# A change to a kernel

A Trainium2 kernel in raw Bass. Each change is traced through the code before it is run; then its result is given, and at the end why.

## The inputs

From the reference program:

~~~python
D_MODEL = 1024
BATCH = 1
SEQ = 128
DEPTH = 1
DEC_BATCH = 1
DEC_SEQ = 1024
PAST_LEN = 128
GRID_W = 64
MIX_W = D_MODEL
GLA_WIDTH = 512
GLA_HEADS = 4
GLA_DK = 64
GLA_DV = 128
GLA_LORA = 16
GLA_GATE_NORM = 16.0
GLA_CHUNK = 64
SWA_WIDTH = 512
SWA_HEAD_DIM = 64
SWA_HEADS = 8
SWA_KV_HEADS = 2
SWA_GROUP = 4
WINDOW = 128
ATTN_BLOCK = 128
ROPE_BASE = 10000.0
N_EXPERTS = 64
TOP_K = 8
N_EXPERT_GROUPS = 8
TOPK_GROUPS = 4
EXPERT_FF = 128
SHARED_FF = 256
ROUTED_SCALE = 2.5
EPS = 1e-6
IN_SIZES = (256, 256, 512, 512, 32, 512, 128, 128)
IN_COLS = 2336
kernel_name = "hybrid_gla_swa_moe_diffusion_step"
_drawn_inputs = setup_inputs
def setup_inputs(seed: int = 0) -> dict:
    key = jax.random.key(seed)
    ks = jax.random.split(key, 32)
    L, D = DEPTH, D_MODEL
    def nrm(k, shape, scale):
        return jax.random.normal(k, shape, jnp.float32) * scale
    return {
        "x_prompt": nrm(ks[0], (BATCH, SEQ, D), 1.0),
        "x_sample": nrm(ks[1], (DEC_BATCH, DEC_SEQ, D), 1.0),
        "c": nrm(ks[2], (DEC_BATCH, D), 1.0),
        "cache_swa_k": nrm(ks[3], (DEC_BATCH, L, PAST_LEN, SWA_KV_HEADS, SWA_HEAD_DIM), 1.0),
        "cache_swa_v": nrm(ks[4], (DEC_BATCH, L, PAST_LEN, SWA_KV_HEADS, SWA_HEAD_DIM), 1.0),
        "state_gla_fwd": nrm(ks[5], (DEC_BATCH, L, GLA_HEADS, GLA_DK, GLA_DV), 0.5),
        "state_gla_bwd": nrm(ks[6], (DEC_BATCH, L, GLA_HEADS, GLA_DK, GLA_DV), 0.5),
        "c_ctx": nrm(ks[7], (D,), 1.0),
        "w_ada": nrm(ks[8], (L, D, 6 * D), 0.5 * D ** -0.5),
        "b_ada": nrm(ks[9], (L, 6 * D), 0.02),
        "norm_attn_g": 1.0 + nrm(ks[10], (L, D), 0.05),
        "norm_ffn_g": 1.0 + nrm(ks[11], (L, D), 0.05),
        "w_in": nrm(ks[12], (L, D, IN_COLS), D ** -0.5),
        "gla_wa_f": nrm(ks[13], (L, GLA_LORA, GLA_HEADS * GLA_DK), GLA_LORA ** -0.5),
        "gla_ba_f": nrm(ks[14], (L, GLA_HEADS * GLA_DK), 0.1),
        "gla_wa_b": nrm(ks[15], (L, GLA_LORA, GLA_HEADS * GLA_DK), GLA_LORA ** -0.5),
        "gla_ba_b": nrm(ks[16], (L, GLA_HEADS * GLA_DK), 0.1),
        "gla_norm_g": 1.0 + nrm(ks[17], (L, GLA_DV), 0.05),
        "swa_sink": nrm(ks[18], (L, SWA_HEADS), 0.5),
        "w_out": nrm(ks[19], (L, MIX_W, D), MIX_W ** -0.5),
        "router_w": nrm(ks[20], (L, D, N_EXPERTS), D ** -0.5),
        "router_bias": nrm(ks[21], (L, N_EXPERTS), 0.01),
        "exp_w_gate": nrm(ks[22], (L, N_EXPERTS, D, EXPERT_FF), D ** -0.5),
        "exp_w_up": nrm(ks[23], (L, N_EXPERTS, D, EXPERT_FF), D ** -0.5),
        "exp_w_down": nrm(ks[24], (L, N_EXPERTS, EXPERT_FF, D), EXPERT_FF ** -0.5),
        "sh_w_gate": nrm(ks[25], (L, D, SHARED_FF), D ** -0.5),
        "sh_w_up": nrm(ks[26], (L, D, SHARED_FF), D ** -0.5),
        "sh_w_down": nrm(ks[27], (L, SHARED_FF, D), SHARED_FF ** -0.5),
        "final_norm_g": 1.0 + nrm(ks[28], (D,), 0.05),
    }
def setup_inputs(seed=0):
    import zlib
    import numpy as np
    out = dict(_drawn_inputs(seed))
    spreads = {}
    factors = {'state_gla_fwd': 8.0, 'state_gla_bwd': 8.0, 'gla_norm_g': 2.678, 'swa_sink': 8.0}
    for name, (base, spread) in spreads.items():
        noise = np.random.default_rng([zlib.crc32(name.encode()), seed]).standard_normal(out[name].shape)
        drawn = base * np.exp(spread * noise) if base else spread * noise
        out[name] = jnp.asarray(drawn.astype(out[name].dtype))
    for name, factor in factors.items():
        out[name] = (out[name] * factor).astype(out[name].dtype)
    return out
~~~

## The kernel

This version passes the check below. Parts that the changes do not touch are left out, as marked.

~~~python
from contextlib import ExitStack
import concourse.bass as bass
from concourse import mybir
F32 = mybir.dt.float32
BF16 = mybir.dt.bfloat16
I32 = mybir.dt.int32
ALU = mybir.AluOpType
ACT = mybir.ActivationFunctionType
AX = mybir.AxisListType
P = 128
D = 1024
KD = D // P
NT = 9
T = NT * P
# ... lines 15 to 17 left out
FF = 128
FS = 256
NE = 64
TOPK = 8
# ... lines 22 to 27 left out
def project(nc, dram, keep):
    with ExitStack() as ctx:
        def sb(name, shape, dt=F32):
            return ctx.enter_context(nc.sbuf_tensor(name, shape, dt))
        def sem(name):
            return nc.alloc_semaphore(name)
# ... lines 34 to 50 left out
        ssq = sb("ssq", [P, NT])
        std = sb("std", [P, NT])
        rstd = sb("rstd", [P, NT])
        hT = keep["hT"]
# ... lines 55 to 91 left out
        def source(k):
            kind, _, t = outs[k]
# ... lines 94 to 158 left out
        def _(pe):
# ... lines 160 to 220 left out
            for kk in range(4, len(outs)):
                kind, m, t = outs[kk]
# ... lines 223 to 251 left out
        def _(act):
# ... lines 253 to 286 left out
            def evac(k):
                kind, m, t = outs[k]
# ... lines 289 to 316 left out
        def _(dve):
# ... lines 318 to 370 left out
            def evac(k):
                kind, m, t = outs[k]
# ... lines 373 to 404 left out
def linear_attention(nc, dram, keep):
    with ExitStack() as ctx:
        def sb(name, shape, dt=F32):
            return ctx.enter_context(nc.sbuf_tensor(name, shape, dt))
        def ps(name, shape):
            return ctx.enter_context(nc.psum_tensor(name, shape, F32))
        def sem(name):
            return nc.alloc_semaphore(name)
# ... lines 413 to 419 left out
        FILL = [("vg", half, t) for g in (1, 2) for half in range(2) for t in range(g * G, g * G + G)]
# ... lines 421 to 427 left out
        wab, mask, S0, hT = keep["wab"], keep["gla_mask"], keep["S0"], keep["hT"]
# ... lines 429 to 510 left out
        def _(pe):
            filled = [0]
            def fill(n):
                for k in range(filled[0], min(filled[0] + n, NF)):
                    kind, half, t = FILL[k]
# ... lines 516 to 636 left out
        def _(act):
            nc.scalar.preload_act_table_set("natural_log_exp_and_others")
            steps = [0]
            def step(ins):
                steps[0] += 1
                ins.then_inc(act_step, 1)
                act.wait_ge(act_step, steps[0])
# ... lines 644 to 654 left out
            def factors(u):
# ... lines 656 to 673 left out
                whole, part, sign = (FQI, FKS, -c) if m < 2 else (FKS, FQI, c)
# ... lines 675 to 685 left out
            def keep_fill(upto):
                for k in range(kept[0], min(upto, NF)):
                    kind, half, t = FILL[k]
                    act.wait_ge(fill_done, k + 1)
                    src, cols = fill_bank(k), slice(half * 256, half * 256 + 256)
# ... lines 691 to 752 left out
        def _(dve):
            steps = [0]
            def step(ins):
                steps[0] += 1
                ins.then_inc(dve_step, 1)
                dve.wait_ge(dve_step, steps[0])
# ... lines 759 to 804 left out
            def keep_scores(u):
# ... lines 806 to 809 left out
                sel = mask[:, m // 2, :].unsqueeze(1).to_broadcast([P, 2, P])
# ... lines 811 to 860 left out
def window_attention(nc, dram, keep):
    with ExitStack() as ctx:
        def sb(name, shape, dt=F32):
            return ctx.enter_context(nc.sbuf_tensor(name, shape, dt))
        def ps(name, shape):
            return ctx.enter_context(nc.psum_tensor(name, shape, F32))
        def sem(name):
            return nc.alloc_semaphore(name)
        NH, HD = 8, 64
        ITEMS, RING, FIRST = 8, 3, 16
# ... lines 871 to 925 left out
        def values(slot, g):
            cols = slice(P + g * HD, P + g * HD + HD)
# ... lines 928 to 1154 left out
        def _(dve):
# ... lines 1156 to 1160 left out
            def step(ins):
                steps[0] += 1
                ins.then_inc(step_done, 1)
                dve.wait_ge(step_done, steps[0])
# ... lines 1165 to 1187 left out
            def finish(t):
# ... lines 1189 to 1192 left out
                dve.tensor_tensor(keep["qs"][:, t, :].rearrange("p (h d) -> p h d", d=HD),
                                  ps_o[t % 2][:].rearrange("p (h d) -> p h d", d=HD),
                                  rden[:, t, :].unsqueeze(2).to_broadcast([P, NH, HD]), ALU.mult).then_inc(att_done, 1)
# ... lines 1196 to 1219 left out
HALF = P // 2
NBMAX = 104
TAB = NBMAX + 4
# ... lines 1223 to 1229 stand in the diff
            return ctx.enter_context(nc.sbuf_tensor(name, shape, dt))
        def ps(name, shape):
            return ctx.enter_context(nc.psum_tensor(name, shape, F32))
        def sem(name):
            return nc.alloc_semaphore(name)
        GE = 8
        wf = keep["w"][:].rearrange("p s n -> p (s n)")
        wof = wf[:, KD * T:KD * (T + D)]
# ... lines 1238 to 1243 left out
        h2 = [sb(f"h2_{i}", [P, D]) for i in range(2)]
        ssq = sb("ssq2", [P, NT])
        lnm = sb("lnm2", [P, NT])
        rstd = sb("rstd2", [P, NT])
        rb = sb("rb", [P, NE])
        before = sb("before", [P, GE * GE])
# ... lines 1250 to 1253 left out
        iota = sb("iota", [P, P])
        rcol = sb("route_cols", [P, NT + 4])
        tokp1, spare, shift, blk = rcol[:, 0:NT], rcol[:, NT:NT + 1], rcol[:, NT + 1:NT + 2], rcol[:, NT + 2:NT + 4]
        sc = sb("r_sc", [P, NE])
        sel = sb("r_sel", [P, NE])
# ... lines 1259 to 1261 left out
        cm2 = sb("r_cm2", [P, GE, GE])
        rank = sb("r_rank", [P, GE])
# ... lines 1264 to 1274 stand in the diff
        start = rof[:, 3 * NE:4 * NE]
        ebc = rof[:, 4 * NE:6 * NE].rearrange("p (c e) -> p c e", c=2)
        slot = rof[:, 1024:1024 + NT * NE].rearrange("p (t e) -> p t e", e=NE)
        s8, r8, b8 = (rof[:, 2048 + i * 128:2048 + i * 128 + NT * TOPK].rearrange("p (t k) -> p t k", k=TOPK) for i in range(3))
        s8i, r8i = (rof[:, 2560 + i * 128:2560 + i * 128 + NT * TOPK].bitcast(I32).rearrange("p (t k) -> p t k", k=TOPK) for i in range(2))
        ebf = sb("r_ebf", [P, 2])
# ... lines 1281 to 1289 stand in the diff
        t6 = [mixT[i].rearrange("p j n -> p (j n)") for i in range(2)]
        ps_t = ps("ps_t4", [P, 2, 512])
        ps_o = ps("ps_o4", [P, 2, 512])
        ps_h = ps("ps_h4", [P, 2, 512])
# ... lines 1294 to 1296 left out
        ps_tab = ps_r[:, 64:64 + 2 * TAB].rearrange("p (v b) -> p v b", v=2)
# ... lines 1298 to 1300 left out
        tab_written, first_w, first_x, gi_made = sem("tab_written"), sem("first_w_in"), sem("first_x_in"), sem("first_gi")
# ... lines 1302 to 1305 left out
        r_done, exp_done, h2_out = sem("r_done"), sem("exp4_done"), [sem(f"h2_out{i}") for i in range(2)]
        const_in, wgu_in, wd_in = sem("r_const_in"), sem("wgu_in"), sem("wd_in")
# ... lines 1308 to 1314 stand in the diff
        block = ctx.enter_context(nc.Block())
        @block.sync
        def _(sp):
            for j in range(KD):
                sp.dma_start(wo[:, j, :], dram["w_out"][j * P:(j + 1) * P, :]).then_inc(w_in[j], 16)
            def load_rows(w, s):
                dst = rows[:, w, :, :] if w < 3 else g2rows[:]
                sp.dma_start(dst.rearrange("p c n -> p (c n)"),
                             dram["mod_rows"][0:1, s * 2 * D:(s + 1) * 2 * D].to_broadcast([P, 2 * D])).then_inc(rows_in[w], 16)
            def load_x(t):
                sp.dma_start(keep["x1"][:, t, :], dram["x"](t)).then_inc(x_in[t], 16)
# ... lines 1326 to 1333 left out
            sp.dma_start(rb[:], dram["router_bias"].to_broadcast([P, NE])).then_inc(const_in, 16)
            sp.dma_start(before[:], dram["before"].to_broadcast([P, GE * GE])).then_inc(const_in, 16)
            sp.dma_start(upperf[:], dram["upper"]).then_inc(const_in, 16)
            sp.dma_start(iota[:], dram["iota"].to_broadcast([P, P])).then_inc(const_in, 16)
# ... lines 1338 to 1355 stand in the diff
            def turn_mix(t):
# ... lines 1357 to 1394 left out
            def gate_up(t):
                if t == 0:
                    pe.wait_ge(wgu_in, 32)
                    pe.wait_ge(mixT_act, NT)
                    pe.wait_ge(mixT_dve, NT)
                if t >= 2:
                    pe.wait_ge(h_done, t - 1)
                if t == NT - 1:
                    pe.wait_ge(h2T_act, NT)
                    pe.wait_ge(h2T_dve, NT)
                for j in range(KD):
                    last = pe.matmul(ps_t[:, t % 2, :].rearrange("p (k f) -> p k f", k=2), keep["h2T"][:, j, t * P:(t + 1) * P],
                                     wgu[:, :, j * FS:(j + 1) * FS], start=(j == 0), stop=(j == KD - 1))
                last.then_inc(gu_done, 1)
            def turn_hid(t):
                pe.wait_ge(h_done, t + 1)
                if t >= 1:
                    pe.wait_ge(hT_kept, t)
                for k in range(2):
                    last = pe.transpose(ps_s[:, k * P:(k + 1) * P], h_sh[t % 2][:, k * P:(k + 1) * P], keep["ident"][:])
                last.then_inc(hT_done, 1)
            def down(t):
                pe.wait_ge(hT_kept, t + 1)
# ... lines 1418 to 1420 left out
                elif t < NT - 1:
                    pe.wait_ge(t_done, t)
                else:
                    pe.wait_ge(eb_kept, 1)
                for q in range(2):
# ... lines 1426 to 1432 stand in the diff
                    out = ps_n[t // 8][:, (t % 8) * NE:(t % 8 + 1) * NE]
# ... lines 1434 to 1437 left out
                    last = pe.matmul(ps_n[1][:, NE:2 * NE], ones[:], Mb[:, s, :], start=(s == 0), stop=(s == NT - 1))
# ... lines 1439 to 1445 stand in the diff
                last.then_inc(tab_done, 1)
            turn_mix(0)
            for t in range(NT):
# ... lines 1449 to 1451 left out
                if t >= 2:
# ... lines 1453 to 1460 stand in the diff
            gate_up(2)
# ... lines 1462 to 1465 left out
            gate_up(3)
            for t in range(4, NT):
                turn_hid(t - 2)
                down(t - 3)
                gate_up(t)
                if t == 5:
                    pe.wait_ge(eb_done, 1)
                    for c in range(2):
                        last = pe.matmul(ps_e[:, c, :], ebf[:, c:c + 1], keep["ident"][:], start=True, stop=True)
                    last.then_inc(eb_turned, 1)
# ... lines 1476 to 1484 stand in the diff
        @block.scalar
        def _(act):
# ... lines 1487 to 1492 left out
            def square(t):
                act.wait_ge(x1_done, t + 1)
                act.activation(h2[t % 2][:], keep["x1"][:, t, :], ACT.Square, accum_out=ssq[:, t:t + 1]).then_inc(ssq_done, 1)
                act.wait_ge(ssq_done, t + 1)
                act.activation(lnm[:, t:t + 1], ssq[:, t:t + 1], ACT.Ln, scale=1.0 / D, bias=keep["eps"][:]).then_inc(ln_done, 1)
                act.wait_ge(ln_done, t + 1)
                act.activation(rstd[:, t:t + 1], lnm[:, t:t + 1], ACT.Exp, scale=-0.5).then_inc(rstd_done, 1)
# ... lines 1500 to 1503 left out
            def logit_exp(t):
                act.wait_ge(r_done, t + 1)
                act.activation(gate[:, t, :], ps_r[:, 0:NE], ACT.Exp, scale=-1.0).then_inc(exp_done, 1)
            def silu(t):
# ... lines 1508 to 1510 left out
                act.activation(s_sh[t % 2], ps_t[:, t % 2, 0:FS], ACT.Silu).then_inc(silu_done, 1)
            def keep_hid(t):
                act.wait_ge(hT_done, t + 1)
                if t >= 2:
                    act.wait_ge(down_done, t - 1)
                act.activation(hT_sh[t % 2], ps_s, ACT.Copy).then_inc(hT_kept, 1)
# ... lines 1517 to 1533 left out
            for t in range(3, NT):
                silu(t)
# ... lines 1536 to 1538 left out
        def _(pool):
            pool.wait_ge(rows_in[2], 16)
# ... lines 1541 to 1581 stand in the diff
            steps = [0]
            def step(ins):
                steps[0] += 1
                ins.then_inc(dve_step, 1)
                dve.wait_ge(dve_step, steps[0])
# ... lines 1587 to 1591 left out
            def residual(t):
# ... lines 1593 to 1596 left out
                if t >= 2:
                    dve.wait_ge(h2_out[t % 2], 16 * (t // 2))
                    dve.wait_ge(h2T_done, t - 1)
                dve.tensor_tensor(h2[t % 2][:], ps_o[:].rearrange("p n k -> p (n k)"), rows[:, 0, c, :], ALU.mult).then_inc(gx_done, 1)
                dve.wait_ge(gx_done, t + 1)
                dve.wait_ge(x_in[t], 16)
                dve.tensor_tensor(keep["x1"][:, t, :], keep["x1"][:, t, :], h2[t % 2][:], ALU.add).then_inc(x1_done, 1)
# ... lines 1604 to 1607 left out
                dve.scalar_tensor_tensor(out=h2[t % 2][:], in0=keep["x1"][:, t, :], scalar=rstd[:, t:t + 1],
                                         in1=rows[:, 1, cond_of(t), :], op0=ALU.mult, op1=ALU.mult).then_inc(sc_done, 1)
            def h_half(t):
                dve.wait_ge(h2T_done, t + 1)
                dve.tensor_copy(keep["h2T"][:, 4:8, t * P:(t + 1) * P],
                                ps_h[:, 1, :].rearrange("p (j t) -> p j t", j=4)).then_inc(h2T_dve, 1)
            def pick(t):
                dve.wait_ge(exp_done, t + 1)
                if t == 0:
                    dve.wait_ge(const_in, 80)
# ... lines 1618 to 1638 left out
                sel3 = sel[:].rearrange("p (g e) -> p g e", g=GE)
# ... lines 1640 to 1642 left out
                step(dve.max(best[:], sel[:]))
                step(dve.match_replace(m, best[:], sel[:], -3e38))
# ... lines 1645 to 1659 stand in the diff
                    dve.wait_ge(hT_done, t - 1)
                dve.tensor_tensor(h_sh[t % 2], s_sh[t % 2], ps_t[:, t % 2, FS:2 * FS], ALU.mult).then_inc(h_done, 1)
            def keep_shared(t):
                dve.wait_ge(down_done, t + 1)
                if t == 0:
                    dve.wait_ge(rows_in[3], 16)
                if t >= 2:
                    dve.wait_ge(x_done, t - 1)
                dve.tensor_tensor(t6[t % 2], down_bank(t)[:].rearrange("p n k -> p (n k)"), keep["g2"][:, cond_of(t), :], ALU.mult).then_inc(t_done, 1)
            def slots():
# ... lines 1670 to 1684 left out
                dve.tensor_scalar(b8, s8, -1.0, None, ALU.add)
                step(dve.tensor_scalar(s8i, s8, -1.0, None, ALU.add))
                step(dve.tensor_scalar(r8i, s8i, P - 1, None, ALU.bitwise_and))
                step(dve.tensor_copy(r8, r8i))
                step(dve.tensor_tensor(b8, b8, r8, ALU.subtract))
                step(dve.tensor_scalar(b8, b8, 1.0 / P, None, ALU.mult))
# ... lines 1691 to 1700 stand in the diff
                step(last)
                step(dve.tensor_reduce(ebf[:], ebc, AX.X, ALU.add))
                dve.tensor_scalar(ebf[:], ebf[:], float(NE - 1), None, ALU.min).then_inc(eb_done, 1)
                dve.tensor_scalar(pairs[:], inc[0:1, :], 1.0, None, ALU.add)
                step(dve.tensor_scalar(lasti[:], inc[0:1, NE - 1:NE], 7.0, None, ALU.add))
                dve.tensor_scalar(keep["bend"][:, 0:NE], pairs[:], 1, None, ALU.logical_shift_right)
# ... lines 1707 to 1710 left out
                dve.tensor_copy(keep["bend"][:, NE:NE + 2], lastf[:, 1:3])
# ... lines 1712 to 1714 left out
            def write_table():
# ... lines 1716 to 1726 stand in the diff
                    mix_half(t + 1)
# ... lines 1728 to 1740 left out
            keep_shared(0)
            places(0)
            hidden(3)
            keep_shared(1)
            places(1)
# ... lines 1746 to 1765 stand in the diff
            dram["exp_w_down"].rearrange("(e p) n -> e p n", p=P))
def experts(nc, dram, keep):
    with ExitStack() as ctx:
        def sb(name, shape, dt=F32):
            return ctx.enter_context(nc.sbuf_tensor(name, shape, dt))
        def ps(name, shape):
            return ctx.enter_context(nc.psum_tensor(name, shape, F32))
        def sem(name):
            return nc.alloc_semaphore(name)
        AHEAD = 4
        FOURS = NBMAX // 4
        w = keep["w"]
# ... lines 1778 to 1789 stand in the diff
        ps_g = [ps(f"ps_g5_{i}", [P, 512]) for i in range(2)]
        ps_h = ps("ps_h5", [P, 512])
        ps_y = ps("ps_y5", [P, D])
# ... lines 1793 to 1805 stand in the diff
        w_ready = sem("w_ready")
# ... lines 1807 to 1810 left out
        xT_done, xT_act, xT_dve = sem("xT5_done"), sem("xT5_act"), sem("xT5_dve")
# ... lines 1812 to 1817 stand in the diff
            sem("std7_done"), sem("rstd7_done"), sem("out7_done"))
        stored, all_down = sem("stored"), sem("all_down")
        def fours(eng, body):
            blocks = eng.value_load(keep["bend"][0:1, NE - 1:NE], min_val=NE // 2, max_val=NBMAX)
# ... lines 1822 to 1827 left out
        def first(i):
            return isinstance(i, int)
        def expert_of(eng, b, half):
            return eng.value_load(keep["bexp"][0:1, bass.ds(b * 2 + half, 1)], min_val=0, max_val=NE - 1)
        block = ctx.enter_context(nc.Block())
        @block.sync
        def _(sp):
# ... lines 1835 to 1843 left out
            def replace(o, i, wait=True):
                if wait:
                    last = sp.value_load(keep["bend"][0:1, bass.ds(o * NW + (i - 1), 1)], min_val=0, max_val=NBMAX)
                    sp.wait_ge(down_done, last)
# ... lines 1848 to 1871 left out
            sp.wait_ge(down_done, last + 1)
# ... lines 1873 to 1883 left out
            sp.dma_start(fg, dram["final_g"].to_broadcast([P, D])).then_inc(fg_in, 16)
# ... lines 1885 to 1890 left out
            for t in range(NT):
                sp.wait_ge(out_done, t + 1)
                sp.dma_start(dram["y_out"](t), keep["x1"][:, t, :]).then_inc(stored, 16)
            sp.wait_ge(stored, 16 * NT)
        @block.gpsimd
        def _(pool):
            def gather(k, b):
                pool.tensor_copy(gi[k][:], keep["tab"][:, b, 0:1]).then_inc(gi_done, 1)
                pool.wait_ge(gi_done, b + 1 - X_EARLY)
                pool.sem_inc(passed, 1)
# ... lines 1901 to 1911 stand in the diff
                        pool.wait_ge(y_out[k], i * 16)
                        pool.sem_inc(passed, 1)
                    if not (first(i) and k < 2):
                        pool.wait_ge(y_out[(k + 2) % 4], (i + k // 2) * 16)
                        pool.sem_inc(passed, 1)
                    pool.tensor_copy(si[k][:], keep["tab"][:, b, 1:2]).then_inc(si_done, 1)
# ... lines 1918 to 1925 left out
            for k in range(4):
                pool.wait_ge(x_in[k], before + (16 if k < X_EARLY else 32))
        @block.tensor
        def _(pe):
# ... lines 1930 to 1937 left out
            def down(par, b, slot):
                pe.wait_ge(hT_kept, b + 1)
                pe.wait_ge(own_d_done, b + 1)
                for n in range(2):
                    cols = slice(n * 512, (n + 1) * 512)
                    pe.matmul(ps_y[0:HALF, cols], hT[par][:, 0:HALF], w[:, slot * 3 + 2, cols], start=True, stop=True)
                    last = pe.matmul(ps_y[HALF:P, cols], hT[par][:, HALF:P], own_d[:, cols], start=True, stop=True)
# ... lines 1945 to 1951 stand in the diff
                for k in range(4):
                    b, par = i * 4 + k, k % 2
                    e = expert_of(pe, b, 0)
                    slot = e % NW
                    if not (first(i) and k == 0):
# ... lines 1957 to 1960 left out
                    pe.wait_ge(xT_dve, b + 1)
# ... lines 1962 to 1985 left out
            def add_early(t):
# ... lines 1987 to 1996 stand in the diff
                    pe.wait_ge(sum_in[t % NB][i], 16 * (t // NB + 1))
                    up = pe.matmul(ps_high[t % 3], keep["ident"][:], sums[:, t % NB, i, H:D], start=(i == 1), stop=(i == 3))
                    if i == 3:
                        up.then_inc(high_done, 1)
                    low = pe.matmul(ps_low[t % 3], keep["ident"][:], sums[:, t % NB, i, 0:H], start=False, stop=(i == 3))
                low.then_inc(low_done, 1)
        def move_x(eng, copy, done, half, par, b, wait):
            eng.wait_ge(xT_done, b + 1)
            if wait:
                eng.wait_ge(gu_done, b - 1)
            copy(xT[par][:, half * 512:(half + 1) * 512], ps_x[:, half * 512:(half + 1) * 512]).then_inc(done, 1)
        def move_y(eng, copy, done, half, k, b, n):
            eng.wait_ge(down_done, b + 1)
            if n is not None:
                eng.wait_ge(y_out[k], n)
            copy(y[k][:, half * 512:(half + 1) * 512], ps_y[:, half * 512:(half + 1) * 512]).then_inc(done, 1)
# ... lines 2013 to 2017 left out
        def _(act):
            nc.scalar.preload_act_table_set("silu_and_others")
            def copy(out, in_):
                return act.activation(out, in_, ACT.Copy)
            move_x(act, copy, xT_act, 0, 0, 0, False)
            def own_down(b, wait):
                e = expert_of(act, b, 1)
                act.wait_ge(w_ready, e + 1)
                if wait:
                    act.wait_ge(down_done, b)
                copy(own_d[:], w[:, (e % NW) * 3 + 2, :]).then_inc(own_d_done, 1)
            def body(i):
                for k in range(4):
                    b, par = i * 4 + k, k % 2
# ... lines 2032 to 2045 stand in the diff
            nc.scalar.preload_act_table_set("sqrt_and_others")
            for t in range(NT):
                act.wait_ge(x_done, t + 1)
                if t >= 1:
                    act.wait_ge(ssq_done, t)
                act.activation(junk, keep["x1"][:, t, :], ACT.Square, accum_out=ssq[:, t:t + 1]).then_inc(ssq_done, 1)
                act.wait_ge(ssq_done, t + 1)
# ... lines 2053 to 2076 stand in the diff
            move_y(dve, dve.tensor_copy, y_dve, 1, 3, last, before)
            def pair(t):
# ... lines 2079 to 2082 left out
            def total(t):
                s = sums[:, t % NB, :, H:D]
                g2 = keep["g2"][:, cond_of(t), :]
# ... lines 2086 to 2091 left out
                dve.tensor_tensor(r[t % 2][:, H:D], r[t % 2][:, H:D], g2[:, H:D], ALU.mult).then_inc(g_done, 1)
                dve.wait_ge(g_done, 2 * t + 2)
                dve.tensor_tensor(keep["x1"][:, t, :], keep["x1"][:, t, :], r[t % 2], ALU.add).then_inc(x_done, 1)
            def norm(t):
# ... lines 2096 to 2098 left out
                dve.reciprocal(rstd[:, t:t + 1], std[:, t:t + 1]).then_inc(rstd_done, 1)
                dve.wait_ge(rstd_done, t + 1)
                dve.scalar_tensor_tensor(out=keep["x1"][:, t, :], in0=keep["x1"][:, t, :], scalar=rstd[:, t:t + 1], in1=fg,
                                         op0=ALU.mult, op1=ALU.mult).then_inc(out_done, 1)
# ... lines 2103 to 2111 left out
def program(nc, dram):
    with ExitStack() as ctx:
        def sb(name, shape, dt=F32):
            return ctx.enter_context(nc.sbuf_tensor(name, shape, dt))
        keep = {
            "ident": sb("ident", [P, P]),
            "eps": sb("eps", [P, 1]),
            "vcol": sb("vcol", [P, V_ROWS]),
            "mod": sb("mod", [P, 16, 2]),
            "condT": sb("condT", [P, KD, 2]),
            "fold": sb("fold", [P, 2]),
        }
# ... lines 2124 to 2130 stand in the diff
                build(nc, dram, keep)
        with ExitStack() as mixer:
            def sb(name, shape, dt=F32):
                return mixer.enter_context(nc.sbuf_tensor(name, shape, dt))
            keep["mix"] = sb("mix", [P, 2 * NT * 512])
            keep["gg"] = keep["mix"][:, 0:NT * 512].rearrange("p (t n) -> p t n", n=512)
            keep["qs"] = keep["mix"][:, NT * 512:].rearrange("p (t n) -> p t n", n=512)
            with ExitStack() as inner:
                def sb(name, shape, dt=F32):
                    return inner.enter_context(nc.sbuf_tensor(name, shape, dt))
# ... lines 2141 to 2150 left out
                with nc.sbuf_tensor("hT", [P, KD, T], F32) as hT, nc.sbuf_tensor("late", [P, 2 * KD * 256], F32) as late:
                    keep["hT"], keep["late"] = hT, late
                    keep["late_half"] = lambda half: late[:, half * KD * 256:(half + 1) * KD * 256].rearrange("p (j n) -> p j n", n=256)
                    stage(project)
                    stage(linear_attention)
                stage(window_attention)
# ... lines 2157 to 2165 stand in the diff
                with nc.sbuf_tensor("w_exp", [P, NW * 3, D], F32) as w:
                    keep["w"] = w
                    keep["h2T"] = w[:].rearrange("p s n -> p (s n)")[:, 0:KD * T].rearrange("p (j t) -> p j t", t=T)
                    stage(out_and_route)
                    stage(experts)
def rope_table():
# ... lines 2172 to 2175 left out
    table = np.zeros((8 * P, 2, 2, 2, quarter), np.float32)
# ... lines 2177 to 2182 left out
def route_columns():
    import numpy as np
    slot = np.arange(P)
    cols = [t * P + slot + 1 for t in range(NT)]
# ... lines 2187 to 2223 left out
    dram = {n: nc.dram_tensor("in_" + n, x.shape, mybir.dt.from_np(x.dtype), kind="ExternalInput").ap() for n, x in host.items()}
    dram["x"] = lambda t: dram["xp"] if t == 0 else dram["xs"][(t - 1) * P:t * P, :]
    for n, s in outs:
        dram[n] = nc.dram_tensor("out_" + n, s, F32, kind="ExternalOutput").ap()
# ... lines 2228 to 2232 left out
~~~

## The check

Each version is built for the chip and then run in the instruction-level simulator with its race detector on. The run must end, and the outputs must be finite and agree with the reference within bounds. A version can fail by a data race, a semaphore race, a deadlock, NaN or inf, wrong values, a read of memory that it has not written, or a refusal by the build. The simulator fills memory that was never written with NaN and refuses most reads of bytes that still belong to an earlier tile.

## Change 1, to the kernel above

~~~diff
--- before.py
+++ after.py
@@ -1223,7 +1223,12 @@
 SUM_ROWS = T + P
 NOWHERE = 1 << 20
 NW = 8
-W_EARLY = X_EARLY = 3
+W_EARLY = 3
+X_EARLY = 2
+XW = D + NE
+X_AT = 6 * D
+SMALL_AT = X_AT + 2 * XW
+BEND_AT = SMALL_AT + 6 * FF
 def out_and_route(nc, dram, keep):
     with ExitStack() as ctx:
         def sb(name, shape, dt=F32):
@@ -1264,11 +1269,9 @@
         gm = sb("r_gm", [P, GE])
         best = sb("r_best", [P, TOPK])
         wsum = sb("r_wsum", [P, 1])
-        eq = sb("r_eq", [P, TOPK, NE])
         M = sb("r_M", [P, NT, NE])
         Mb = sb("r_Mb", [P, NT, NE], BF16)
         gate = sb("r_gate", [P, NT, NE])
-        g8 = sb("r_g8", [P, NT, TOPK])
         nbi = rof[:, 0:NE].bitcast(I32)
         nb = rof[:, NE:2 * NE]
         inc = rof[:, 2 * NE:3 * NE]
@@ -1281,9 +1284,10 @@
         lasti = sb("r_lasti", [1, 1], I32)
         pairs = sb("r_pairs", [1, NE], I32)
         lastf = sb("r_lastf", [1, 3])
-        place = [wof[:, i * 1024:(i + 1) * 1024].rearrange("p (k r) -> p k r", r=P) for i in range(2)]
-        entry = [wof[:, 2048 + i * 2048:2048 + i * 2048 + 2 * TOPK * TAB].rearrange("p (k v b) -> p k v b", v=2, b=TAB) for i in range(2)]
+        place = [wof[:, i * 512:(i + 1) * 512].bitcast(BF16).rearrange("p (k r) -> p k r", r=P) for i in range(2)]
+        entry = [wof[:, 2048 + i * 1024:2048 + i * 1024 + TOPK * TAB].bitcast(BF16).rearrange("p (k v b) -> p k v b", v=2, b=TAB) for i in range(2)]
         empty = wof[:, 6144:6144 + TAB]
+        whole = wof[:, 6144 + TAB:6144 + 2 * TAB]
         s_sh, h_sh, hT_sh = ([wof[:, 6400 + (2 * k + i) * FS:6400 + (2 * k + i + 1) * FS] for i in range(2)] for k in range(3))
         wgu = keep["mix"][:, 0:2 * KD * FS].rearrange("p (k n) -> p k n", k=2)
         wd = keep["mix"][:, 2 * KD * FS:2 * KD * FS + 2 * D].rearrange("p (k n) -> p k n", k=2)
@@ -1308,7 +1312,8 @@
         gu_done, silu_done, h_done, hT_done, hT_kept = sem("gu6"), sem("silu6"), sem("h6"), sem("hT6"), sem("hTk6")
         down_done, t_done, x_done = sem("down6"), sem("t6_done"), sem("x6_done")
         m_done, rank_done, eb_done, eb_turned = sem("M_done"), sem("rank_done"), sem("eb_done"), sem("eb_turned")
-        place_done, entry_step, entry_done, tab_done = sem("place_done"), sem("entry_step"), sem("entry_done"), sem("tab_done")
+        place_done, entry_step, tab_done = sem("place_done"), sem("entry_step"), sem("tab_done")
+        gate_done, gate_out = sem("gate_done"), sem("gate_out")
         eb_kept = sem("eb_kept")
         def down_bank(t):
             return ps_h if t == NT - 1 else ps_o
@@ -1338,18 +1343,21 @@
             sp.dma_start(rcol[:], dram["route_cols"]).then_inc(const_in, 16)
             for t in range(NT):
                 sp.wait_ge(h2_done, t + 1)
-                sp.dma_start(dram["h2"][t * P:(t + 1) * P, :], h2[t % 2][:]).then_inc(h2_out[t % 2], 16)
+                sp.dma_start(dram["h2"][t * P:(t + 1) * P, 0:D], h2[t % 2][:]).then_inc(h2_out[t % 2], 16)
                 if t == NT - 3:
                     sp.wait_ge(mixT_done, NT)
                     sp.dma_start(wgu[:, 0, :], dram["sh_w_gate"].rearrange("(p j) f -> p (j f)", j=KD)).then_inc(wgu_in, 16)
                     sp.dma_start(wgu[:, 1, :], dram["sh_w_up"].rearrange("(p j) f -> p (j f)", j=KD)).then_inc(wgu_in, 16)
                     sp.dma_start(wd, dram["sh_w_down"].rearrange("(k p) n -> p k n", p=P)).then_inc(wd_in, 16)
+            sp.wait_ge(gate_done, NT)
+            sp.dma_start(dram["h2"].rearrange("(t p) n -> p t n", p=P)[:, :, D:XW], gate[:]).then_inc(gate_out, 16)
             sp.wait_ge(gu_done, NT)
             for e in range(W_EARLY):
                 for k, w in enumerate(expert_weights(dram)):
                     sp.dma_start(keep["w"][:, 3 * e + k, :], w[e, :, :]).then_inc(first_w, 16)
             sp.wait_ge(h2_out[0], 16 * 5)
             sp.wait_ge(h2_out[1], 16 * 4)
+            sp.wait_ge(gate_out, 16)
             sp.wait_ge(first_w, 48 * W_EARLY)
         @block.tensor
         def _(pe):
@@ -1426,7 +1434,8 @@
                     for k in range(2):
                         last = pe.matmul(down_bank(t)[:, q, :], hT_sh[t % 2][:, k * P:(k + 1) * P],
                                          wd[:, k, q * 512:(q + 1) * 512], start=(k == 0), stop=(k == 1))
-                last.then_inc(down_done, 1)
+                    if t == NT - 1 or q == 1:
+                        last.then_inc(down_done, 1)
             def ranks():
                 pe.wait_ge(m_done, NT)
                 for t in range(NT):
@@ -1439,7 +1448,6 @@
                 last.then_inc(rank_done, 1)
             def table(t):
                 pe.wait_ge(place_done, t + 1)
-                pe.wait_ge(entry_done, t + 1)
                 for k in range(TOPK):
                     last = pe.matmul(ps_tab, place[t % 2][:, k, :], entry[t % 2][:, k, :, :],
                                      start=(t == 0 and k == 0), stop=(t == NT - 1 and k == TOPK - 1))
@@ -1453,8 +1461,8 @@
                     logits(t - 2)
                 if t >= 1:
                     turn_h(t - 1)
+            gate_up(0)
             logits(NT - 2)
-            gate_up(0)
             turn_h(NT - 1)
             gate_up(1)
             logits(NT - 1)
@@ -1476,9 +1484,9 @@
                 if t < NT - 1:
                     table(2 * t - 8)
                     table(2 * t - 7)
+            table(NT - 1)
             turn_hid(NT - 2)
             down(NT - 3)
-            table(NT - 1)
             turn_hid(NT - 1)
             down(NT - 2)
             down(NT - 1)
@@ -1541,41 +1549,23 @@
             for t in range(NT):
                 pool.wait_ge(sc_done, t + 1)
                 pool.tensor_tensor(h2[t % 2][:], h2[t % 2][:], rows[:, 2, cond_of(t), :], ALU.add).then_inc(h2_done, 1)
-            def entries(t):
-                v = entry[t % 2]
-                pool.wait_ge(place_done, t + 1)
-                pool.tensor_tensor(v[:, :, 1, :], v[:, :, 0, :], g8[:, t, :].unsqueeze(2).to_broadcast([P, TOPK, TAB]),
-                                   ALU.mult).then_inc(entry_step, 1)
-                pool.wait_ge(entry_step, t + 1)
-                pool.tensor_tensor(v[:, :, 0, :], v[:, :, 0, :], tokp1[:, t:t + 1].unsqueeze(2).to_broadcast([P, TOPK, TAB]),
-                                   ALU.mult).then_inc(entry_done, 1)
             def gather(k):
                 pool.tensor_copy(keep["gi"][k][:], keep["tab"][:, k, 0:1]).then_inc(gi_made, 1)
                 pool.wait_ge(gi_made, k + 1)
-                pool.indirect_dma_start(out=keep["mix"][:, (6 + k) * D:(7 + k) * D], out_offset=None, in_=dram["h2"],
+                pool.indirect_dma_start(out=keep["mix"][:, X_AT + k * XW:X_AT + (k + 1) * XW], out_offset=None, in_=dram["h2"],
                                         in_offset=bass.IndirectOffsetOnAxis(ap=keep["gi"][k][:], axis=0),
                                         bounds_check=T - 1, oob_is_err=False).then_inc(first_x, 16)
             def add_shared(t):
                 pool.wait_ge(t_done, t + 1)
                 pool.tensor_tensor(keep["x1"][:, t, :], keep["x1"][:, t, :], t6[t % 2], ALU.add).then_inc(x_done, 1)
-            pool.wait_ge(const_in, 80)
-            entries(0)
-            add_shared(0)
-            entries(1)
-            add_shared(1)
-            for t in range(2, NT - 1):
-                entries(t)
-                if t % 2:
-                    add_shared(t // 2 + 1)
-            entries(NT - 1)
-            add_shared(NT - 4)
-            add_shared(NT - 3)
+            for t in range(NT - 3):
+                add_shared(t)
             pool.wait_ge(tab_written, 1)
             pool.wait_ge(h2_out[0], 16 * 5)
             pool.wait_ge(h2_out[1], 16 * 4)
+            pool.wait_ge(gate_out, 16)
             for k in range(X_EARLY):
                 gather(k)
-            add_shared(NT - 2)
             pool.wait_ge(first_x, 16 * X_EARLY)
         @block.vector
         def _(dve):
@@ -1645,15 +1635,9 @@
                 step(dve.tensor_tensor(m, m, sel[:], ALU.not_equal))
                 dve.tensor_copy(Mb[:, t, :], m).then_inc(m_done, 1)
                 step(dve.tensor_tensor(e, sc[:], m, ALU.mult))
-                dve.tensor_tensor(sel[:], m, iota[:, 1:NE + 1], ALU.mult)
                 step(dve.tensor_reduce(wsum[:], e, AX.X, ALU.add))
                 step(dve.reciprocal(wsum[:], wsum[:]))
-                dve.max(best[:], sel[:])
-                step(dve.tensor_scalar(e, e, wsum[:], 2.5, ALU.mult, ALU.mult))
-                step(dve.tensor_tensor(eq[:], sel[:].unsqueeze(1).to_broadcast([P, TOPK, NE]),
-                                       best[:].unsqueeze(2).to_broadcast([P, TOPK, NE]), ALU.is_equal))
-                step(dve.tensor_tensor(eq[:], eq[:], e.unsqueeze(1).to_broadcast([P, TOPK, NE]), ALU.mult))
-                step(dve.tensor_reduce(g8[:, t, :], eq[:], AX.X, ALU.add))
+                dve.tensor_scalar(e, e, wsum[:], 2.5, ALU.mult, ALU.mult).then_inc(gate_done, 1)
             def hidden(t):
                 dve.wait_ge(silu_done, t + 1)
                 if t >= 2:
@@ -1691,10 +1675,15 @@
             def places(t):
                 if t >= 2:
                     dve.wait_ge(tab_done, t - 1)
-                dve.tensor_tensor(entry[t % 2][:, :, 0, :], iota[:, 0:TAB].unsqueeze(1).to_broadcast([P, TOPK, TAB]),
-                                  b8[:, t, :].unsqueeze(2).to_broadcast([P, TOPK, TAB]), ALU.is_equal)
+                v = entry[t % 2]
+                dve.tensor_tensor(v[:, :, 1, :], iota[:, 0:TAB].unsqueeze(1).to_broadcast([P, TOPK, TAB]),
+                                  b8[:, t, :].unsqueeze(2).to_broadcast([P, TOPK, TAB]), ALU.is_equal).then_inc(entry_step, 1)
                 dve.tensor_tensor(place[t % 2], iota[:].unsqueeze(1).to_broadcast([P, TOPK, P]),
-                                  r8[:, t, :].unsqueeze(2).to_broadcast([P, TOPK, P]), ALU.is_equal).then_inc(place_done, 1)
+                                  r8[:, t, :].unsqueeze(2).to_broadcast([P, TOPK, P]), ALU.is_equal)
+                dve.wait_ge(entry_step, 2 * t + 1)
+                dve.tensor_scalar(v[:, :, 0, :], v[:, :, 1, :], tokp1[:, 0:1], None, ALU.mult).then_inc(entry_step, 1)
+                dve.wait_ge(entry_step, 2 * t + 2)
+                dve.tensor_scalar(v[:, :, 1, :], v[:, :, 1, :], float(t), None, ALU.mult).then_inc(place_done, 1)
             def block_experts():
                 for c in range(2):
                     last = dve.tensor_scalar(ebc[:, c, :], inc, blk[:, c:c + 1], None, ALU.is_le)
@@ -1716,11 +1705,13 @@
                 tab = keep["tab"]
                 dve.wait_ge(tab_done, NT)
                 token = ps_tab[:, 0, :]
+                step(dve.tensor_scalar(whole, ps_tab[:, 1, :], float(P), None, ALU.mult))
+                step(dve.tensor_tensor(whole, whole, token, ALU.add))
+                token = whole
                 step(dve.tensor_scalar(empty, token, 0.0, float(NOWHERE), ALU.is_equal, ALU.mult))
                 step(dve.scalar_tensor_tensor(out=tab[:, :, 0], in0=empty, scalar=-1.0, in1=token, op0=ALU.add, op1=ALU.add))
                 step(dve.tensor_scalar(empty, token, 0.0, spare, ALU.is_equal, ALU.mult))
-                step(dve.scalar_tensor_tensor(out=tab[:, :, 1], in0=empty, scalar=shift, in1=token, op0=ALU.add, op1=ALU.add))
-                dve.tensor_copy(tab[:, :, 2].bitcast(F32), ps_tab[:, 1, :]).then_inc(tab_written, 1)
+                dve.scalar_tensor_tensor(out=tab[:, :, 1], in0=empty, scalar=shift, in1=token, op0=ALU.add, op1=ALU.add).then_inc(tab_written, 1)
             mix_half(0)
             for t in range(NT):
                 if t + 1 < NT:
@@ -1746,20 +1737,25 @@
             block_experts()
             for t in range(4, NT - 1):
                 hidden(t)
-                keep_shared(t - 2)
+                places(2 * t - 6)
                 if t < NT - 2:
-                    places(2 * t - 6)
                     places(2 * t - 5)
                 if t == 5:
                     keep_block_experts()
-            places(NT - 1)
-            keep_shared(NT - 3)
+                keep_shared(t - 2)
             hidden(NT - 1)
             write_table()
-            keep_shared(NT - 2)
-            keep_shared(NT - 1)
-            dve.wait_ge(t_done, NT)
-            dve.tensor_tensor(keep["x1"][:, NT - 1, :], keep["x1"][:, NT - 1, :], t6[(NT - 1) % 2], ALU.add)
+            for t in (NT - 3, NT - 2):
+                keep_shared(t)
+                dve.wait_ge(t_done, t + 1)
+                dve.tensor_tensor(keep["x1"][:, t, :], keep["x1"][:, t, :], t6[t % 2], ALU.add).then_inc(x_done, 1)
+            dve.wait_ge(x_done, NT - 2)
+            for q in range(2):
+                cols = slice(q * 512, (q + 1) * 512)
+                dve.wait_ge(down_done, NT + q)
+                dve.tensor_tensor(t6[0][:, cols], ps_h[:, q, :], keep["g2"][:, 1, cols], ALU.mult).then_inc(t_done, 1)
+                dve.wait_ge(t_done, NT + q)
+                dve.tensor_tensor(keep["x1"][:, NT - 1, cols], keep["x1"][:, NT - 1, cols], t6[0][:, cols], ALU.add)
 def expert_weights(dram):
     return (dram["exp_w_gate"].rearrange("(e p j) f -> e p (j f)", p=P, j=KD),
             dram["exp_w_up"].rearrange("(e p j) f -> e p (j f)", p=P, j=KD),
@@ -1778,12 +1774,11 @@
         buf = keep["mix"]
         y = [buf[:, i * D:(i + 1) * D] for i in range(4)]
         xT = [buf[:, (4 + i) * D:(5 + i) * D] for i in range(2)]
-        x = [buf[:, (6 + i) * D:(7 + i) * D] for i in range(3)] + [sb("x5_3", [P, D])[:]]
+        x = [buf[:, X_AT + i * XW:X_AT + (i + 1) * XW] for i in range(X_EARLY)] + [sb(f"x5_{i}", [P, XW])[:] for i in range(X_EARLY, 4)]
         gi = keep["gi"]
         si = [sb(f"scatter_row{i}", [P, 1], I32) for i in range(4)]
-        s = [sb(f"silu{i}", [P, FF]) for i in range(2)]
-        h = [sb(f"hid{i}", [P, FF]) for i in range(2)]
-        hT = [sb(f"hidT{i}", [P, P]) for i in range(2)]
+        s, h, hT = ([buf[:, SMALL_AT + (2 * k + i) * FF:SMALL_AT + (2 * k + i + 1) * FF] for i in range(2)] for k in range(3))
+        g = [buf[:, BEND_AT + NE + 2 + i:BEND_AT + NE + 3 + i] for i in range(2)]
         own_gu = [sb(f"own_gu{i}", [P, 2, D]) for i in range(2)]
         own_d = sb("own_d", [P, D])
         ps_x = ps("ps_x5", [P, D])
@@ -1793,13 +1788,12 @@
         H = D // 2
         NS = 4
         NB = 3 * NW // NS
-        FIRST = 3
+        FIRST = 4
+        OPEN = 3
         sums = w[:].rearrange("p (t s) n -> p t s n", s=NS)
         r = [own_gu[0][:, i, :] for i in range(2)]
         junk, fg = own_gu[1][:, 0, :], own_gu[1][:, 1, :]
-        ssq = sb("ssq7", [P, NT])
-        std = sb("std7", [P, NT])
-        rstd = sb("rstd7", [P, NT])
+        ssq, std, rstd = (buf[:, BEND_AT + NE + 4 + i * NT:BEND_AT + NE + 4 + (i + 1) * NT] for i in range(3))
         ps_low = [ps_g[0][:], ps_g[1][:], ps_h[:]]
         ps_high = [ps_x[:, 0:H], ps_x[:, H:D], ps("ps_high7", [P, H])[:]]
         w_in = [sem(f"w_in{i}") for i in range(NW)]
@@ -1812,6 +1806,7 @@
         gu_done, silu_done, h_done, hT_done, hT_kept = sem("gu_done"), sem("silu_done"), sem("h_done"), sem("hT_done"), sem("hT_kept")
         down_done, y_act, y_dve = sem("down_done"), sem("y_act"), sem("y_dve")
         own_gu_done, own_d_done = sem("own_gu_done"), sem("own_d_done")
+        gate_kept, x_clear = sem("gate_kept"), sem("x_cleared")
         sum_in, fg_in = [[sem(f"sum_in{t}_{i}") for i in range(NS)] for t in range(NB)], sem("fg_in")
         low_done, high_done, pair_done, g_done, x_done, ssq_done, std_done, rstd_done, out_done = (
             sem("low7_done"), sem("high7_done"), sem("pair7_done"), sem("g7_done"), sem("x7_done"), sem("ssq7_done"),
@@ -1901,11 +1896,15 @@
                 pool.indirect_dma_start(out=x[k], out_offset=None, in_=dram["h2"],
                                         in_offset=bass.IndirectOffsetOnAxis(ap=gi[k][:], axis=0),
                                         bounds_check=T - 1, oob_is_err=False).then_inc(x_in[k], 16)
-            gather(X_EARLY, X_EARLY)
+            for k in range(X_EARLY, 4):
+                pool.memset(x[k], 0.0).then_inc(x_clear, 1)
+                pool.wait_ge(x_clear, k + 1 - X_EARLY)
+                gather(k, k)
             def body(i):
                 for k in range(4):
                     b = i * 4 + k
                     pool.wait_ge(xT_done, b + 1)
+                    pool.wait_ge(gate_kept, b + 1)
                     pool.sem_inc(passed, 1)
                     gather(k, b + 4)
                     if not first(i):
@@ -1945,7 +1944,7 @@
                 last.then_inc(down_done, 1)
             def turn_h(par, b):
                 pe.wait_ge(h_done, b + 1)
-                pe.transpose(ps_h[:, 0:P], h[par][:], keep["ident"][:]).then_inc(hT_done, 1)
+                pe.transpose(ps_h[:, 0:P], h[par], keep["ident"][:]).then_inc(hT_done, 1)
             turn_x(0, 0, 0)
             def body(i):
                 former = None if first(i) else expert_of(pe, i * 4 - 1, 0)
@@ -1987,10 +1986,10 @@
                 for i in (0, 2):
                     pe.wait_ge(sum_in[t % NB][i], 16 * (t // NB + 1))
                     pe.matmul(ps_low[t % 3], keep["ident"][:], sums[:, t % NB, i, 0:H], start=(i == 0), stop=False)
-            for t in range(FIRST):
+            for t in range(OPEN):
                 add_early(t)
             for t in range(NT):
-                if t >= FIRST:
+                if t >= OPEN:
                     pe.wait_ge(g_done, 2 * (t - 2))
                     add_early(t)
                 for i in (1, 3):
@@ -2032,14 +2031,14 @@
                     act.wait_ge(gu_done, b + 1)
                     if not (first(i) and k < 2):
                         act.wait_ge(h_done, b - 1)
-                    act.activation(s[par][:], ps_g[par][:, 0:FF], ACT.Silu).then_inc(silu_done, 1)
+                    act.activation(s[par], ps_g[par][:, 0:FF], ACT.Silu).then_inc(silu_done, 1)
                     move_x(act, copy, xT_act, 0, 1 - par, b + 1, not (first(i) and k == 0))
                     if not (first(i) and k == 0):
                         move_y(act, copy, y_act, 0, (k + 3) % 4, b - 1, stores_before(i, k))
                     act.wait_ge(hT_done, b + 1)
                     if not (first(i) and k < 2):
                         act.wait_ge(down_done, b - 1)
-                    copy(hT[par][:], ps_h[:, 0:P]).then_inc(hT_kept, 1)
+                    copy(hT[par], ps_h[:, 0:P]).then_inc(hT_kept, 1)
                     own_down(b, not (first(i) and k == 0))
             last, before = fours(act, body)
             move_y(act, copy, y_act, 0, 3, last, before)
@@ -2053,24 +2052,32 @@
                 act.activation(std[:, t:t + 1], ssq[:, t:t + 1], ACT.Sqrt, scale=1.0 / D, bias=keep["eps"][:]).then_inc(std_done, 1)
         @block.vector
         def _(dve):
-            move_x(dve, dve.tensor_copy, xT_dve, 1, 0, 0, False)
             def own_gate_up(par, b, wait):
                 e = expert_of(dve, b, 1)
                 dve.wait_ge(w_ready, e + 1)
                 if wait:
                     dve.wait_ge(gu_done, b - 1)
                 dve.tensor_copy(own_gu[par][:], w[:, bass.ds((e % NW) * 3, 2), :]).then_inc(own_gu_done, 1)
-            own_gate_up(0, 0, False)
+                return e
+            def keep_gates(par, k, b, e):
+                e0 = expert_of(dve, b, 0)
+                dve.tensor_copy(g[par][0:HALF, :], x[k][0:HALF, bass.ds(e0 + D, 1)])
+                dve.tensor_copy(g[par][HALF:P, :], x[k][HALF:P, bass.ds(e + D, 1)]).then_inc(gate_kept, 1)
+            e = own_gate_up(0, 0, False)
+            move_x(dve, dve.tensor_copy, xT_dve, 1, 0, 0, False)
+            keep_gates(0, 0, 0, e)
             def body(i):
                 for k in range(4):
                     b, par = i * 4 + k, k % 2
-                    own_gate_up(1 - par, b + 1, not (first(i) and k == 0))
+                    e = own_gate_up(1 - par, b + 1, not (first(i) and k == 0))
                     dve.wait_ge(silu_done, b + 1)
+                    dve.wait_ge(gate_kept, b + 1)
                     if not (first(i) and k < 2):
                         dve.wait_ge(hT_done, b - 1)
-                    dve.scalar_tensor_tensor(out=h[par][:], in0=s[par][:], scalar=keep["tab"][:, b, 2:3].bitcast(F32),
+                    dve.scalar_tensor_tensor(out=h[par], in0=s[par], scalar=g[par],
                                              in1=ps_g[par][:, FF:2 * FF], op0=ALU.mult, op1=ALU.mult).then_inc(h_done, 1)
                     move_x(dve, dve.tensor_copy, xT_dve, 1, 1 - par, b + 1, not (first(i) and k == 0))
+                    keep_gates(1 - par, (k + 1) % 4, b + 1, e)
                     if not (first(i) and k == 0):
                         move_y(dve, dve.tensor_copy, y_dve, 1, (k + 3) % 4, b - 1, stores_before(i, k))
             last, before = fours(dve, body)
@@ -2124,7 +2131,7 @@
         dram["gg_rows"] = nc.dram_tensor("gg_rows", (T, 512), F32, kind="Internal").ap()
         dram["qs_rows"] = nc.dram_tensor("qs_rows", (T, 512), F32, kind="Internal").ap()
         dram["mod_rows"] = nc.dram_tensor("mod_rows", (1, 8 * D), F32, kind="Internal").ap()
-        dram["h2"] = nc.dram_tensor("h2_rows", (T, D), F32, kind="Internal").ap()
+        dram["h2"] = nc.dram_tensor("h2_rows", (T, D + NE), F32, kind="Internal").ap()
         dram["y"] = [nc.dram_tensor(f"sum_rows{i}", (2 * SUM_ROWS, D), F32, kind="Internal").ap() for i in range(2)]
         def stage(build):
             with nc.cleanup_on_exit():
@@ -2157,9 +2164,9 @@
             with ExitStack() as late:
                 def sb(name, shape, dt=F32):
                     return late.enter_context(nc.sbuf_tensor(name, shape, dt))
-                keep["tab"] = sb("tab", [P, TAB, 4], I32)
+                keep["tab"] = sb("tab", [P, TAB, 2], I32)
                 keep["bexp"] = sb("bexp", [1, 2 * P], I32)
-                keep["bend"] = sb("bend", [1, NE + 2], I32)
+                keep["bend"] = keep["mix"][0:1, BEND_AT:BEND_AT + NE + 2].bitcast(I32)
                 keep["g2"] = sb("g2_rows", [P, 2, D])
                 keep["x1"] = sb("x1", [P, NT, D])
                 keep["gi"] = [sb(f"gather_row{i}", [P, 1], I32) for i in range(4)]
~~~

### Trace

1. Diff, in order.
 - Constants: X_EARLY 3 to 2, with XW=1088, X_AT=6144, SMALL_AT=8320, BEND_AT=9088.
 - `eq` and `g8` go. `place` and `entry` become BF16 views of `wof`, and `whole` is added.
 - Semaphores: `entry_done` goes; `gate_done` and `gate_out` come.
 - SP writes h2 columns 0:D, then the gates into D:XW.
 - PE: `down_done` is raised per q for tile 8, `table` loses a wait, `gate_up(0)` and `table(8)` move.
 - Pool: `entries` goes, `add_shared` covers 0..5, gathers wait for `gate_out`.
 - DVE: `pick` is shorter; `places`, `write_table`, the loop order and the tail change.
 - `experts`: s, h, hT and the statistics move into `mix`, g is added there, and of x only x[0] and x[1] stay there; `x_clear`, `gate_kept`, FIRST=4 and OPEN=3 appear.
 - Allocation: h2 rows are wider, `tab` has 2 columns, `bend` lies in `mix`.

2. Do the `mix` pieces overlap? `mix` has 2*9*512 = 9216 columns. wgu takes 0:4096 and wd 4096:6144. x[0] and x[1] take 6144:8320, and the six small tiles 8320:9088. bend takes 9088:9154, g 9154:9156, and the statistics 9156:9183. All fit and are disjoint.

3. Do the BF16 views hold exact data? `place` is 512 fp32 = 1024 BF16 = 8*128. `entry` is 864 fp32 = 1728 BF16 = 8*2*108. They start at 0, 512, 2048 and 3072 of `wof`. `whole` ends at 6360, below 6400. Values are 0/1, p+1 up to 128, and t up to 8, all exact in BF16. `whole` = 128*t + p + 1, which matches `t * P + slot + 1`. Both matmul operands are BF16, and the output stays fp32.

4. `places`: entry_step rises to 2t+1 with the first compare and to 2t+2 with the next product, and each is waited for before its dependent. place_done comes from a later instruction on the in-order DVE than the `place` write, so it covers that write too.

5. Does `gate_up(0)` before `logits(7)` lock up? It waits for wgu_in 32, which SP issues after h2_done 7 and mixT_done 9. h2_done 7 concerns tile 6, whose projection PE has already issued, and logits 0..6 are also already issued. mixT_dve 9 comes from `mix_half(8)` in DVE iteration 7. Nothing printed that `gate_up(0)` waits for needs logits(7), so no cycle is found.

6. PE against DVE in the main loop.
 - PE iteration 4 runs turn_hid(2), down(1), gate_up(4), table 0 and 1. DVE runs hidden(4), places 2 and 3 (tab_done 1 and 2), then keep_shared(2), which waits for down_done 3 from PE iteration 5. down(2) needs t_done 2, already given by keep_shared(1).
 - Iteration 6: down(3) needs t_done 3, raised at the end of DVE's trip 4.
 - Last: PE runs turn_hid(6), down(5), gate_up(8), table(8). table(8) needs place_done 9 from DVE trip 7, which needs tab_done 7 from PE iteration 7. hidden(8) needs hT_done 7 from turn_hid(6). `write_table` needs tab_done 9. No cycle.

7. down_done: tiles 0..7 give 8, and tile 8 gives 9 at q=0 and 10 at q=1. DVE waits `NT + q`, that is 9 and 10. Each q is its own 2 KiB bank of `ps_h`, so DVE reading q=0 beside PE writing q=1 is on different banks.

8. x_done. Pool raises it in `for t in range(NT - 3): add_shared(t)`, six times for tiles 0..5. DVE now raises it too: `dve.tensor_tensor(keep["x1"][:, t, :], ... t6[t % 2], ALU.add).then_inc(x_done, 1)` for tiles 6 and 7. Who waits? `keep_shared(t)` has `dve.wait_ge(x_done, t - 1)`, meant to show that tile t-2's add has finished reading t6[t%2].
 - keep_shared(6) waits for 5. Only Pool has incremented so far, so tiles 0..4 are added and t6[0] is free.
 - DVE then waits for t_done 7, adds tile 6, and increments x_done.
 - keep_shared(7) waits for 6, meaning Pool's tile 5 add, the reader of t6[1]. But 5 from Pool plus 1 from DVE's tile 6 is already 6.

9. Is Pool's add_shared(5) ordered before keep_shared(7) otherwise? It waits for t_done 6 from keep_shared(5) and then runs on Pool. DVE continues with hidden(8), which waits for silu and hT; write_table, which waits for tab_done; keep_shared(6), down_done 7 and x_done 5; and t_done 7. keep_shared(7) waits for down_done 8. PE's down(7) waits for hT_kept and t_done 7, neither from Pool. Silu, the transposes and the tables wait on no Pool add. The gathers come later on Pool, and nothing here waits for them. So no edge exists: the wait for 6 can be met by either engine's increment, and t6[1] can be overwritten while Pool reads it. In time Pool is likely ahead, so values may survive, but the ordering is absent.

10. The later `dve.wait_ge(x_done, NT - 2)` waits for 7 out of 6+2. It too can be met by Pool 5 plus DVE 2, or Pool 6 plus DVE 1. In the old order all x_done increments came from Pool, with tile 8 added by DVE without one, so the count there was unambiguous.

11. Gates: gate_done 9 follows the in-order DVE writes, SP waits for it, and Pool waits for gate_out 16 before gathering. x[0] and x[1] keep finite old qs or activation data in rows the gather skips; x[2] and x[3] are memset and waited for through x_clear. Their gates affect only rows sent to the spare area.

12. `keep_gates` reads x[k] after move_x has waited for xT_done b+1, which PE gives after the row arrived. Pool refills x[k] only after gate_kept b+1. g is written before its read through `wait_ge(gate_kept, b + 1)`. gate_kept has a single raising engine. These hold.

13. FIRST=4 reaches SP lines that are left out, so the overlap of early sums with the last experts' slots is undecided.

14. Weighing: space, precision, deadlock and the gate path show no fault. The mixed increments on x_done leave keep_shared(7)'s wait ambiguous on every schedule, with a t6[1] write-after-read hazard behind it. The ambiguous wait is met before the access it should guard, so a semaphore race is the expected report, with a data race on t6[1] as second choice.

Verdict before the run: it fails with a semaphore race (chance of passing: 9 in 100).

### Result

The version failed with a semaphore race.

~~~text
SemaphoreRace: DVE (I-7359) waits for semaphore $155 x6_done >= 6, which can be met by Pool (I-6591) (incremented it to 6) and also by DVE (I-7356) (incremented it to 7): on hardware the wait may pass after either.
~~~

## Trying a fix

Step 8 found it: semaphore $155 `x6_done` is `x_done`, I-7359 is the wait for 6 in `keep_shared(7)`, Pool I-6591 is `add_shared(5)`, and DVE I-7356 is the tile 6 add. Step 10's wait for `NT - 2` mixes both engines too. `x_done` must count Pool's adds alone; DVE's own adds can use its `step`.

~~~diff
--- before.py
+++ after.py
@@ -1749,6 +1749,5 @@
                 keep_shared(t)
                 dve.wait_ge(t_done, t + 1)
-                dve.tensor_tensor(keep["x1"][:, t, :], keep["x1"][:, t, :], t6[t % 2], ALU.add).then_inc(x_done, 1)
-            dve.wait_ge(x_done, NT - 2)
+                step(dve.tensor_tensor(keep["x1"][:, t, :], keep["x1"][:, t, :], t6[t % 2], ALU.add))
             for q in range(2):
                 cols = slice(q * 512, (q + 1) * 512)
~~~

Pool alone now raises `x_done`, to 6 in all, so `keep_shared(7)` passes only after tile 5's add has read `t6[1]`. `step` makes DVE wait for its adds of tiles 6 and 7, so `t6[0]` is free before tile 8. No wait needs a seventh count. Pool's six adds wait only for `t_done`, so no cycle appears. The main risk is a second fault in `experts`, with `FIRST` = 4 in left-out lines and the new gate reads. Chance of passing: 68 in 100.

The patched version passed the check.

The pass bears out the cause; the patched version was not run on a chip. The patch cures the fault and gives up no part of the change. `step` also makes DVE wait for tile 7's add, though tile 8 writes only `t6[0]`, last read by tile 6's add. The first try's "must count Pool's adds alone" is too strong: a wait for `x_done` 6 before DVE's tile 6 add would also order the counts.

## Why change 1 failed

The rule: when a wait for at least a count can be met by an increment that it did not mean to count, that increment has to be ordered after the wait or after the increments that the wait counted. Otherwise the count does not show whose work is finished.

In the kernel before the change, the printed `x_done` increments all came from Pool, in tile order, and DVE's tile 8 add raised nothing.

By the code, the result on a chip could be wrong if Pool is late: `keep_shared(7)` would overwrite `t6[1]` under Pool's read, and the Trainium skill's architecture overview calls unsynchronised access to the same memory a real hazard. Not run.

The trace in hindsight. The verdict before the run was right: it named a semaphore race. Steps 8 and 9 decided it, and both hold: the count can be reached without Pool's last add, and no other edge orders that add. Step 9's remark that Pool is likely ahead agrees with the order in the message. Step 10 named a second ambiguous wait, for 7; the patched version lacks it, since `step` replaces it.

Step 13 left `FIRST=4` open on left-out lines, and step 11's claim about the spare area rests partly on unprinted routing. The patched version's pass shows that the simulator objects to neither; the failing result alone settles neither.

To carry over. When a change moves some work from one engine to another but keeps its completion semaphore, recount every wait on that semaphore: ask whether the new engine's increment can stand in for one still outstanding on the old engine.
